# Decoder layer with parallel state-space and attention branches and feed-forward block

A Trainium2 kernel in raw Bass, and a series of changes to it. Each change is traced through the code, then its result is given.

SP streams weight units into a ring of `SLOTS = 4` raw buffers; ScalarE makes the high part of each unit, VectorE the low part, and TensorE multiplies both parts with a split activation into PSUM pairs `A` and `B`. A loop over `G = 8` groups projects and convolves the channels of group g while the state-space step of group g - 1 runs between its 20 units, using the PSUM banks from `M` upward. Attention heads, gated merging of the two branches and the feed-forward block follow in the same style. All order between engines comes from counting semaphores such as `lo_ready`, `unit_used`, `pair_free` and `g_ready`, and each engine runs its own instruction stream in program order.

## The inputs

The reference program's inputs, by name, type and shape:

~~~text
x: float32 [1, 256, 2048]
attn_norm_w: float32 [1, 2048]
w_in: float32 [1, 2048, 16960]
ssm_conv_w: float32 [1, 4, 6144]
ssm_conv_b: float32 [1, 6144]
dt_bias: float32 [1, 64]
a_log: float32 [1, 64]
d_skip: float32 [1, 64]
ssm_norm_w: float32 [1, 4096]
attn_sinks: float32 [1, 32]
w_ssm_out: float32 [1, 4096, 2048]
w_attn_out: float32 [1, 2048, 2048]
w_o: float32 [1, 2048, 2048]
ffn_norm_w: float32 [1, 2048]
w_ffn_in: float32 [1, 2048, 11264]
ffn_conv_w: float32 [1, 3, 5632]
ffn_conv_b: float32 [1, 5632]
w_ffn_out: float32 [1, 5632, 2048]
final_norm_w: float32 [2048]
~~~

## The kernel

This version passes the check below. Parts that the changes do not touch are left out, as marked.

~~~python
from contextlib import ExitStack
import concourse.bass as bass
from concourse import mybir
F32 = mybir.dt.float32
F32R = mybir.dt.float32r
ALU = mybir.AluOpType
ACT = mybir.ActivationFunctionType
AX = mybir.AxisListType
ds = bass.ds
P = 128
SEQ = 256
TT = SEQ // P
D = 2048
KD = D // P
DI = 4096
SH, HD = 64, 64
G, NS = 8, 128
HG = SH // G
GW = DI // G
AH, KVH = 32, 4
HK = AH // KVH
FF = 5632
TAPS, FTAPS = 4, 3
EPS = 1e-5
BIG = 3.0e38
C_Z = 0
C_X = C_Z + DI
C_B = C_X + DI
C_C = C_B + G * NS
C_DT = C_C + G * NS
C_Q = C_DT + SH
C_K = C_Q + AH * HD
C_GS = C_K + 2 * KVH * HD
C_GA = C_GS + D
SLOTS = 4
SLOT = 1024
W2 = 256
W5 = 512
U_KV = 0
U_DT = U_KV + 8
U_G, G_UN = U_DT + 1, 20
U_X, X_UN = U_G + G_UN * G, 16
U_Q, Q_UN = U_X + X_UN, 8
U_M, M_UN, M_IT = U_Q + Q_UN * (KVH - 1), 40, D // W5
U_O = U_M + M_UN * M_IT - 8
U_F, F_UN, F_IT = U_O + 32, 8, FF // W2
U_E, E_UN, E_IT = U_F + F_UN * F_IT, 2 * (FF // P) // 2, 2
UNITS = U_E + E_UN * E_IT
KF = FF // P
OUT_COLS = slice(0, 5 * D // 8), slice(5 * D // 8, D)
HEAD_TILES = 2, 4, 5, 7, 9, 11, 13, 15
J_G = 1
J_X = J_G + 5 * G // 2
J_Q = J_X + 1
J_M = J_Q + KVH - 1
J_OA, J_OB = J_M + 2 * M_IT, J_M
H_G = 1
H_X = H_G + 5 * G
H_Q = H_X + 2
H_F = H_Q + 2 * (KVH - 1)
PC = {}
# ... lines 62 to 67 left out
PW = _at
def build(nc, x, params, w_in, w_ssm, w_attn, w_o, w_fi, w_fo, fnorm, out):
# ... lines 70 to 73 left out
    with ExitStack() as ctx:
# ... lines 75 to 98 left out
        KB, NA, NSM = 1024, 48, DI // P
# ... lines 100 to 147 left out
        cum_rows = nc.dram_tensor("cum_rows", (G, HG * SEQ), F32, kind="Internal").ap()
# ... lines 149 to 160 left out
        ps = ctx.enter_context(nc.psum_tensor("ps", [P, 8, 512], F32))
        A, B, M = 0, 2, 4
        def sem(name):
            return ctx.enter_context(nc.semaphore(name))
        raw_landed = [sem(f"raw_landed{i}") for i in range(SLOTS)]
        hi_ready, lo_ready, unit_used = sem("hi_ready"), sem("lo_ready"), sem("unit_used")
        pair_free = {A: sem("pair_a_free"), B: sem("pair_b_free")}
        x_landed = [sem(f"x_landed{j}") for j in range(4)]
        h1_landed = [sem(f"h1_landed{t}") for t in range(TT)]
        norm_landed, par_landed, fw_landed = sem("norm_landed"), sem("par_landed"), sem("fw_landed")
        ident_ready, consts_ready, squares_done = sem("ident_ready"), sem("consts_ready"), sem("squares_done")
        mean_ready, rstd_ready = sem("mean_ready"), sem("rstd_ready")
        panel_added, rb_ready, rt_turned = sem("panel_added"), sem("rb_ready"), sem("rt_turned")
        norm_turned, uh_ready, u_ready = sem("norm_turned"), sem("uh_ready"), sem("u_ready")
        dt_abs, dt_exp, dt_done, dt_turned, dtt_ready = (sem("dt_abs"), sem("dt_exp"), sem("dt_done"),
                                                         sem("dt_turned"), sem("dtt_ready"))
        cum_done, acol_ready, cum_stored = sem("cum_done"), sem("acol_ready"), sem("cum_stored")
        k_turned, kdup_ready, k_cur, v_cur = sem("k_turned"), sem("kdup_ready"), sem("k_cur"), sem("v_cur")
        q_scaled = sem("q_scaled")
        scores_done, logits_done, max_ready = sem("scores_done"), sem("logits_done"), sem("max_ready")
        exps_done, probs_ready, probs_turned, pt_ready = (sem("exps_done"), sem("probs_ready"),
                                                          sem("probs_turned"), sem("pt_ready"))
        pv_done, attn_out = sem("pv_done"), sem("attn_out")
        sv_ready, z_scaled, rows_landed, rows_used = sem("sv_ready"), sem("z_scaled"), sem("rows_landed"), sem("rows_used")
        conv_first, conv_done, sz_ready = sem("conv_first"), sem("conv_done"), sem("sz_ready")
        decay_ready, x_turned, g_ready = sem("decay_ready"), sem("x_turned"), sem("g_ready")
        y_done, y_skipped, y_gated, y_squared = sem("y_done"), sem("y_skipped"), sem("y_gated"), sem("y_squared")
        y_summed, y_meaned, y_mean_ready, y_rstd = sem("y_summed"), sem("y_meaned"), sem("y_mean_ready"), sem("y_rstd")
        y_spread, y_rt, y_kept = sem("y_spread"), sem("y_rt"), sem("y_kept")
        ah_ready, al_ready = sem("ah_ready"), sem("al_ready")
        half_kept, cs_ready = sem("second_half_kept"), sem("cs_ready")
        sgs_ready, sga_ready = sem("sgs_ready"), sem("sga_ready")
        merged, m_turned, mh_ready, ml_ready = sem("merged"), sem("m_turned"), sem("mh_ready"), sem("ml_ready")
        gs_ready, fconv_first, fconv_done, gelu_ready = (
            sem("gs_ready"), sem("fconv_first"), sem("fconv_done"), sem("gelu_ready"))
        ht_ready, hh_ready, hl_ready = sem("ht_ready"), sem("hh_ready"), sem("hl_ready")
        tile0_done = sem("tile0_done")
        y_final, out_written = (sem("y_final_vector"), sem("y_final_scalar")), sem("out_written")
        def pcol(name, i=0, n=1):
            return par[:, ds(i + PC[name], n)]
        block = ctx.enter_context(nc.Block())
        @block.sync
        def _(sp):
            def load_x(j):
                for t in range(TT):
                    c = slice(j * W5, (j + 1) * W5)
                    sp.dma_start(x_tok[:, t, c], x_v[t][:, c]).then_inc(x_landed[j], 16)
            def load(s, d, src, kt, w):
                if s >= SLOTS:
                    sp.wait_ge(lo_ready, d + (s - SLOTS + 1))
                dst = raw[:, s % SLOTS, 0:kt * w].rearrange("p (k n) -> p k n", k=kt)
                return sp.dma_start(dst, src)
            def stream(s, d, name, k0, kt, c, w):
                load(s, d, wv[name][:, k0:k0 + kt, ds(c, w)], kt, w).then_inc(raw_landed[s % SLOTS], 16)
            def columns(s, d, name, c, k):
                for i in range(k // 4):
                    stream(s + i, d, name, 4 * i, 4, c, W2)
            def rows(s, d, name, c, k):
                for i in range(k // 2):
                    stream(s + i, d, name, 2 * i, 2, c, W5)
            load_x(0)
            sp.dma_start(par[:, 0:KD], params[:, 0:KD]).then_inc(norm_landed, 16)
            def keys(i):
                stream(U_KV + i, 0, "in", 2 * i, 2, C_K, W5)
# ... lines 225 to 235 left out
            def group(g, d):
                for i in range(4):
                    stream(U_G + i, d, "in", 8 * (i % 2), 8, g * NS + (C_B, C_C)[i // 2], P)
                columns(U_G + 4, d, "in", g * GW + C_X, KD)
                columns(U_G + 8, d, "in", g * GW + (C_X + W2), KD)
                columns(U_G + 12, d, "in", g * GW + C_Z, KD)
            def group_end(g, d):
                columns(U_G + 16, d, "in", g * GW + (C_Z + W2), KD)
            def row_load(g):
                sp.dma_start(rows_b[:].rearrange("p h c n -> p (h c n)"),
                             cum_rows[g:g + 1, :].to_broadcast([P, HG * SEQ])).then_inc(rows_landed, 16)
            group(0, 0)
            sp.wait_ge(acol_ready, 1)
            sp.dma_start(cum_rows.rearrange("g (h n) -> (g h) n", h=HG), act_rows[:]).then_inc(cum_stored, 16)
            group_end(0, 0)
            sp.wait_ge(cum_stored, 16)
# ... lines 252 to 263 left out
            def merge_block(d, n):
                rows(U_M, d, "ssm", n, DI // P)
                rows(U_M + 16, d, "in", n + C_GA, KD)
                rows(U_M + 24, d, "attn", n, KD)
# ... lines 268 to 291 left out
        def _(po):
# ... lines 293 to 319 left out
            def root(n, t0=0, t1=TT):
                po.wait_ge(mean_ready, n)
                po.tensor_tensor(rstd[:, t0:t1], ssum[:, t0:t1], neghalf[:, t0:t1], ALU.pow).then_inc(rstd_ready, 1)
            root(1)
            def y_root(k):
                po.wait_ge(y_mean_ready, k + 1)
                po.tensor_tensor(rstd[:], ssum[:], neghalf[:], ALU.pow).then_inc(y_rstd, 1)
            with po.Fori(0, G) as g:
                y_root(g)
            def k_static(h):
                po.tensor_copy(kcur[:], kdup[:, ds(h, 1), :].rearrange("p a n -> p (a n)")).then_inc(k_cur, 1)
            def v_static(h):
                po.tensor_copy(vcur[:], vtok[:, :, ds(h * HD, HD)]).then_inc(v_cur, 1)
            def q_scaled_in(j, pair, n):
                po.wait_ge(pair_free[pair], n)
                q = qT[:, 2 * j:2 * j + 2, :]
                po.tensor_tensor(q, q, rt[:, None, :].to_broadcast([P, 2, SEQ]), ALU.mult).then_inc(q_scaled, 1)
# ... lines 337 to 352 left out
        def _(act):
            def hi_of(s, d):
                act.wait_ge(raw_landed[s % SLOTS], d * 4 + 16 * (s // SLOTS + 1))
                if s >= SLOTS:
                    act.wait_ge(unit_used, d + (s - SLOTS + 1))
                act.activation(hi[:, s % SLOTS, :], raw[:, s % SLOTS, :], ACT.Copy).then_inc(hi_ready, 1)
            def half_keep(pair, done):
                act.wait_ge(unit_used, done)
                act.activation(hb[:], ps[:, pair:pair + 2, SEQ:2 * SEQ], ACT.Copy).then_inc(half_kept, 1)
            def x_squares(t, j):
# ... lines 363 to 367 left out
            def tile_hi(name, base, k):
                act.wait_ge(norm_turned, base + k + 1)
                act.activation(uHL[:, k, 0, :], ps[:, M + k % 4, 0:SEQ], ACT.Identity,
                               scale=pcol(name, k)).then_inc(uh_ready, 1)
            def norm_hi(name, base, panel):
                for k in range(4 * panel, 4 * panel + 4):
                    tile_hi(name, base, k)
# ... lines 375 to 387 left out
            def dt_keep():
                act.wait_ge(unit_used, U_DT + 1)
                act.activation(hb[0:SH, 0], ps[0:SH, M + 1, SEQ:2 * SEQ], ACT.Copy)
                act.activation(hb[0:SH, 1], ps[SH:P, M + 1, 0:SEQ], ACT.Copy).then_inc(half_kept, 1)
# ... lines 392 to 396 left out
            def att_exps(h, i):
                act.wait_ge(max_ready, h * 4 + (i + 1))
                S = stat[:, i]
# ... lines 400 to 405 left out
            def att_turned(h, i):
                act.wait_ge(probs_turned, h * 4 + (i + 1))
                act.activation(pT[:, i % 2], ps[:, M + 2:M + 4, :].rearrange("p b n -> p (b n)")[:, 0:6 * P],
                               ACT.Copy).then_inc(pt_ready, 1)
            def att_keep(h, i):
                act.wait_ge(pv_done, h * 4 + (i + 1))
                act.activation(acts[:, ds(h * 4 + (NSM + i), 1), :].rearrange("p a n -> p (a n)"),
                               ps[:, M + 3, SEQ:2 * SEQ], ACT.Copy).then_inc(attn_out, 1)
            def att_side(h, u, older=True, newer=True):
                if u == 1 and older:
                    att_keep(h - 1, 1)
# ... lines 417 to 430 left out
                if u == 7 and newer:
                    att_keep(h, 0)
                    att_turned(h, 1)
                    att_exps(h, 2)
            def conv_start(n, tiles):
                act.wait_ge(cs_ready, n)
                for i, (slot, ch) in enumerate(tiles):
# ... lines 438 to 440 left out
            def silu_conv(k):
                act.wait_ge(conv_done, k * 3 + 3)
                act.activation(sv[:].rearrange("p a n -> p (a n)"), cv[:].rearrange("p a n -> p (a n)"),
                               ACT.Silu).then_inc(sv_ready, 1)
            def silu_gate(k):
                act.wait_ge(z_scaled, k * 2 + 2)
                act.activation(szb[:], szb[:], ACT.Silu).then_inc(sz_ready, 1)
# ... lines 448 to 453 left out
            def decays(k):
                act.drain()
                for c in (0, 2):
                    act.activation(dec[:, :, c, :], dec[:, :, c, :], ACT.Exp, scale=-1.0)
            def cross_decays(k):
                for h in range(HG):
                    last = act.activation(dec[:, h, 1, :], rows_b[:, h, 1, :], ACT.Exp,
                                          bias=acol[:, 2, ds(k * HG + h, 1)])
                last.then_inc(decay_ready, 1)
            def rows_done(k):
                act.wait_ge(decay_ready, k + 1)
                act.sem_inc(rows_used, 1)
            def y_squares(k):
                act.wait_ge(y_gated, k + 1)
                act.activation(ysq[:], y[:], ACT.Square).then_inc(y_squared, 1)
            def group(g, odd, it, body):
                def release(q):
                    act.wait_ge(pair_free[(A, B)[(5 * odd + q) % 2]], it * 5 + ((5 * odd + q) // 2 + J_G + 1))
                def second(q, done):
                    release(q - 1)
                    half_keep((A, B)[(5 * odd + q) % 2], done)
                for u in range(G_UN):
                    hi_of(U_G + u, g * G_UN)
                    if u == 2 and not (isinstance(g, int) and g == 0):
                        second(-1, g * G_UN + U_G)
                    if u in (6, 10, 14, 18):
                        second(u // 4 - 1, g * G_UN + (U_G + u // 4 * 4))
                    if u == 7:
                        conv_start(g * 3 + 1, ((4, g + 32), (5, g + 40)))
                    if u == 11:
                        conv_start(g * 3 + 2, ((0, g * 4), (1, g * 4 + 1)))
                    if u == 15:
                        conv_start(g * 3 + 3, ((2, g * 4 + 2), (3, g * 4 + 3)))
                    body(u)
            def ssd_side(k, u, at_squares=16):
                if u == 0:
                    drops(k, 0)
                if u == 1:
                    drops(k, 1)
                if u == 2:
                    silu_conv(k)
                if u == 4:
                    silu_gate(k)
                if u == 5:
                    decays(k)
                    cross_decays(k)
                if u == 6:
                    rows_done(k)
                if u == at_squares:
                    y_squares(k)
            def keys_side(u):
# ... lines 505 to 508 left out
                if u == 1:
                    act.wait_ge(unit_used, U_DT)
                    act.wait_ge(rb_ready, 1)
                    for t in range(TT):
# ... lines 513 to 528 left out
            with act.Fori(1, G // 2) as it:
                for odd in range(2):
                    g = it * 2 + odd
                    group(g, odd, it, lambda u: ssd_side(g - 1, u))
            def gate(dst, pair, done, ready):
                act.wait_ge(unit_used, done)
                for t in range(TT):
                    act.activation(dst[:, t, :], ps[:, pair + t, :], ACT.Sigmoid,
# ... lines 537 to 549 left out
            def q_second(h):
                act.wait_ge(pair_free[A], h + J_Q)
                half_keep(B, h * Q_UN + U_Q)
            def q_block(h, body, older=True):
                for u in range(Q_UN):
                    hi_of(U_Q + u, h * Q_UN)
# ... lines 556 to 575 left out
            def merge_gates(d, u):
                if u == 26:
                    gate(sga, B, d + (U_M + 24), sga_ready)
            def next_gate(d, u):
                if u == 2:
                    gate(sgs, B, d + U_M, sgs_ready)
            def attn_hi(i):
                act.activation(aHa[:, 4 * i:4 * i + 4, :], acts[:, NSM + 4 * i:NSM + 4 * i + 4, :],
                               ACT.Copy).then_inc(ah_ready, 1)
# ... lines 585 to 607 left out
            def merged_hi(i):
                act.wait_ge(m_turned, i + 1)
                act.activation(mH[:, 4 * i:4 * i + 4, :], ps[:, M:M + 4, 0:SEQ],
                               ACT.Copy).then_inc(mh_ready, 1)
# ... lines 612 to 646 left out
            def gelu(f):
                act.wait_ge(fconv_done, f + 1)
                act.activation(gv[:], gv[:], ACT.Gelu).then_inc(gelu_ready, 1)
            def h_hi(f):
                act.wait_ge(ht_ready, f + 1)
                act.activation(hH[:, ds(f * 2, 2), :], ht[:], ACT.Copy).then_inc(hh_ready, 1)
            def gate_half(f):
                act.wait_ge(pair_free[B], f + J_OB)
                half_keep(A, f * F_UN + (U_F + 4))
            def value_half(f):
                act.wait_ge(pair_free[A], f + (J_OA + 1))
                half_keep(B, f * F_UN + (U_F + F_UN))
# ... lines 659 to 701 left out
        def _(ve):
            def lo_of(s, d):
                ve.wait_ge(hi_ready, d + (s + 1))
                ve.tensor_tensor(lo[:, s % SLOTS, :], raw[:, s % SLOTS, :], hi[:, s % SLOTS, :].bitcast(F32),
                                 ALU.subtract).then_inc(lo_ready, 1)
            def mean(n, t0=0, t1=TT):
                ve.tensor_reduce(ssum[:, t0:t1, None], ss[:, t0:t1, 0:n], op=ALU.add, axis=AX.X)
                ve.drain()
                ve.tensor_scalar(ssum[:, t0:t1], ssum[:, t0:t1], 1.0 / D, EPS, ALU.mult, ALU.add).then_inc(mean_ready, 1)
# ... lines 711 to 715 left out
            def norm_lo(name, base, panel):
                for k in range(4 * panel, 4 * panel + 4):
                    tile_lo(name, base, k)
# ... lines 719 to 726 left out
            def spread(n):
                ve.wait_ge(rstd_ready, n)
                ve.tensor_copy(rb[:], rstd[:, :, None].to_broadcast([P, TT, P])).then_inc(rb_ready, 1)
            def take_rt(n):
                ve.wait_ge(rt_turned, n)
                ve.tensor_copy(rt[:], ps[:, M, 0:SEQ])
                ve.drain()
            def halves(dst, pair, n):
                ve.wait_ge(half_kept, n)
                ve.tensor_tensor(dst, ps[:, pair:pair + 2, 0:SEQ], hb[:], ALU.add).then_inc(pair_free[pair], 1)
            def scaled(dst, pair, n):
                halves(dst, pair, n)
                ve.drain()
                return ve.tensor_tensor(dst, dst, rt[:, None, :].to_broadcast([P, 2, SEQ]), ALU.mult)
# ... lines 741 to 749 left out
            W = lambda i: dtw[:, i, :]
# ... lines 751 to 776 left out
            def atanh_terms(*ns):
                for n in ns:
                    ve.scalar_tensor_tensor(out=W(5), in0=W(5), scalar=1.0 / n, in1=W(4), op0=ALU.add, op1=ALU.mult)
                    ve.drain()
# ... lines 781 to 787 left out
            def dt_side(u):
# ... lines 789 to 799 left out
                if u == 13:
                    ve.wait_ge(dt_turned, 1)
                    ve.tensor_copy(dtt[:].rearrange("p a c n -> p (a c n)"), ps[:, M, 0:2 * TT * SH]).then_inc(dtt_ready, 1)
                if u == 17:
                    skips = par[:, PC["d_skip"]:PC["d_skip"] + SH].rearrange("p (i j) -> p i j", j=2)
# ... lines 805 to 807 left out
            def pairs(t):
                return t.rearrange("p (j b) -> p j b", b=2)
            def att_logits(h, i):
                S = stat[:, i]
# ... lines 812 to 827 left out
            def att_probs(h, i):
                S = stat[:, i]
# ... lines 830 to 836 left out
                ve.tensor_tensor(lg[:, i, :, P:3 * P], lg[:, i, :, P:3 * P], r[:, :, 1:2].to_broadcast([P, 2, 2 * P]),
                                 ALU.mult).then_inc(probs_ready, 1)
            def att_first(h, u, older=True):
                if u in (0, 2) and older:
                    att_probs(h - 1, 2 + u // 2)
                if u in (4, 6):
                    att_probs(h, u // 2 - 2)
            def att_side(h, u, older=True):
                if u == 0 and older:
                    att_logits(h - 1, 3)
                if u in (2, 4, 6):
                    att_logits(h, u // 2 - 1)
            def conv_scaled(pair, n):
                scaled(cs[:], pair, n).then_inc(cs_ready, 1)
            def conv_rest(n0, tiles):
                ve.wait_ge(conv_first, n0 + 2)
                for tap in range(TAPS - 1):
                    sh = TAPS - 1 - tap
                    for i, (slot, ch) in enumerate(tiles):
                        last = ve.scalar_tensor_tensor(out=cv[:, slot, sh:SEQ], in0=cs[:, i, 0:SEQ - sh],
                                                       scalar=pcol("conv_w", ch * TAPS + tap), in1=cv[:, slot, sh:SEQ],
                                                       op0=ALU.mult, op1=ALU.add)
                        if tap == TAPS - 2 and i == 1:
                            last.then_inc(conv_done, 1)
                    ve.drain()
            def gate_scaled_z(g, odd, it, j):
                scaled(szb[:, 2 * j:2 * j + 2, :], (A, B)[(5 * odd + 3 + j) % 2], g * 5 + (H_G + 4 + j)).then_inc(z_scaled, 1)
            def group(g, odd, it, body):
                for u in range(G_UN):
                    lo_of(U_G + u, g * G_UN)
                    if u == 2 and not (isinstance(g, int) and g == 0):
                        gate_scaled_z(g - 1, 1 - odd, it, 1)
                    if u in (6, 10, 14):
                        conv_scaled((A, B)[(5 * odd + u // 4 - 1) % 2], g * 5 + (H_G + u // 4))
                    if u == 7:
                        conv_rest(g * 6, ((4, g + 32), (5, g + 40)))
                    if u == 11:
                        conv_rest(g * 6 + 2, ((0, g * 4), (1, g * 4 + 1)))
                    if u == 15:
                        conv_rest(g * 6 + 4, ((2, g * 4 + 2), (3, g * 4 + 3)))
                    body(u)
                    if u == 18:
                        gate_scaled_z(g, odd, it, 0)
            def heads(t):
                return t.rearrange("p (h d) -> p h d", h=HG)
            def bc(t):
                return t[:, :, None].to_broadcast([P, HG, HD])
            def ssd_inputs(k):
                ve.wait_ge(x_turned, k + 1)
                ve.tensor_tensor(cbm[:].rearrange("p a n -> p (a n)"), ps[:, M, 0:3 * P],
                                 masks[:].rearrange("p a n -> p (a n)"), ALU.mult)
                for c in range(TT):
                    ve.tensor_tensor(heads(xd[:, c, :]), heads(ps[:, M + 1 + c, :]), bc(dtt[:, 0, c, ds(k * HG, HG)]),
                                     ALU.mult)
            def ssd_blocks(k, half):
                if half == 0:
                    ve.wait_ge(decay_ready, k + 1)
                d = dec[:, 4 * half:4 * half + 4].rearrange("p h c n -> p h (c n)")
                m = cbm[:].rearrange("p c n -> p (c n)")[:, None, :].to_broadcast([P, 4, 3 * P])
                ve.tensor_tensor(d, d, m, ALU.mult).then_inc(g_ready, 1)
            def ssd_skip(k):
                ve.wait_ge(y_done, k + 1)
                for i in range(4):
                    o = (i % 2) * SEQ
                    last = ve.scalar_tensor_tensor(out=y[:, i, :], in0=sv[:, i, :], scalar=dch[:, ds(k * 4 + i, 1)],
                                                   in1=ps[:, M + 1 + i // 2, o:o + SEQ], op0=ALU.mult, op1=ALU.add)
                last.then_inc(y_skipped, 1)
            def ssd_gate(k):
                ve.wait_ge(sz_ready, k + 1)
                ve.tensor_tensor(y[:], y[:], szb[:], ALU.mult).then_inc(y_gated, 1)
            def ssd_sum(k):
                ve.wait_ge(y_squared, k + 1)
                ve.tensor_reduce(ysum[:, :, None], ysq[:].rearrange("p i n -> p n i"), op=ALU.add, axis=AX.X) \
                    .then_inc(y_summed, 1)
            def ssd_mean(k):
                ve.wait_ge(y_meaned, k + 1)
                ve.tensor_scalar(ssum[:], ps[:, M + 3, SEQ:SEQ + TT], EPS, None, ALU.add).then_inc(y_mean_ready, 1)
            def ssd_spread(k):
                ve.wait_ge(y_rstd, k + 1)
                ve.tensor_copy(rb[:], rstd[:, :, None].to_broadcast([P, TT, P])).then_inc(y_spread, 1)
            def ssd_scale(k):
                ve.wait_ge(y_rt, k + 1)
                for i in range(4):
                    last = ve.scalar_tensor_tensor(out=acts[:, ds(k * 4 + i, 1), :].rearrange("p a n -> p (a n)"),
                                                   in0=y[:, i, :], scalar=pcol("ssm_norm", k * 4 + i),
                                                   in1=ps[:, M + 3, 0:SEQ], op0=ALU.mult, op1=ALU.mult)
                last.then_inc(y_kept, 1)
            STEPS = dict(inputs=5, low=8, high=9, skip=12, gate=13, sum=17, mean=19)
            def ssd_side(k, u, at=STEPS, older=True):
                if u == 0 and older:
                    ssd_spread(k - 1)
                if u == 3 and older:
                    ssd_scale(k - 1)
                if u == at["inputs"]:
                    ve.drain()
                    ssd_inputs(k)
                    ve.drain()
                if u == at["low"]:
                    ssd_blocks(k, 0)
                if u == at["high"]:
                    ssd_blocks(k, 1)
                if u == at["skip"]:
                    ssd_skip(k)
                    ve.drain()
                if u == at["gate"]:
                    ssd_gate(k)
                if u == at["sum"]:
                    ssd_sum(k)
                if u == at["mean"]:
                    ssd_mean(k)
            group(0, 0, 0, dt_side)
            group(1, 1, 0, lambda u: ssd_side(0, u, older=False))
            with ve.Fori(1, G // 2) as it:
                for odd in range(2):
                    g = it * 2 + odd
                    group(g, odd, it, lambda u: ssd_side(g - 1, u))
            LAST_STEPS = dict(inputs=5, low=7, high=8, skip=11, gate=12, sum=13, mean=15)
            for u in range(X_UN):
                lo_of(U_X + u, 0)
                if u == 2:
                    gate_scaled_z(G - 1, 1, 0, 1)
                ssd_side(G - 1, u, LAST_STEPS)
                if u == 6:
                    halves(qT[:, 0:2, :], A, H_X + 1)
                if u == 10:
                    halves(qT[:, 2:4, :], B, H_X + 2)
            ssd_spread(G - 1)
            def q_first(h, u):
                if u == 6:
                    ve.wait_ge(scores_done, h * 4 + 2)
                    halves(qT[:, 0:2, :], A, h * 2 + (H_Q + 1))
            def q_rest(h, u):
                if u == 2:
                    ve.wait_ge(scores_done, h * 4)
                    halves(qT[:, 2:4, :], B, h * 2 + H_Q)
            def branch_lo(n, dst, src, h):
                ve.wait_ge(ah_ready, n)
                ve.tensor_tensor(dst, src, h.bitcast(F32), ALU.subtract).then_inc(al_ready, 1)
            for u in range(Q_UN):
                att_first(0, u, older=False)
                lo_of(U_Q + u, 0)
                if u == 1:
# ... lines 979 to 991 left out
            def merge_ssm(m, d, u):
                if u == 18:
                    ve.wait_ge(unit_used, d + (U_M + 16))
                    ve.wait_ge(sgs_ready, m * TT + TT)
                    ve.tensor_tensor(mraw[:, :, ds(m * W5, W5)], ps[:, A:A + 2, :], sgs[:], ALU.mult) \
                        .then_inc(pair_free[A], 1)
            def merge_attn(m, done):
                ve.wait_ge(unit_used, done)
                ve.wait_ge(sga_ready, m * TT + TT)
                ve.tensor_tensor(sga[:], ps[:, A:A + 2, :], sga[:], ALU.mult).then_inc(pair_free[A], 1)
# ... lines 1002 to 1030 left out
            def merged_lo(i):
                ve.wait_ge(mh_ready, i + 1)
                ve.tensor_tensor(mL[:, 4 * i:4 * i + 4, :], ps[:, M:M + 4, 0:SEQ],
                                 mH[:, 4 * i:4 * i + 4, :].bitcast(F32), ALU.subtract).then_inc(ml_ready, 1)
# ... lines 1035 to 1046 left out
            def add_panel(done, pair, j):
                ve.wait_ge(unit_used, done)
                cols = slice(j * W5, (j + 1) * W5)
                ve.tensor_tensor(h1[:, :, cols], h1[:, :, cols], ps[:, pair:pair + 2, :], ALU.add).then_inc(panel_added, 1)
# ... lines 1051 to 1069 left out
            def gate_scaled(f):
                scaled(gs[:], A, f * 2 + (H_F + 1)).then_inc(gs_ready, 1)
# ... lines 1072 to 1131 left out
            for t in range(TT):
                if t == 0:
                    ve.wait_ge(tile0_done, 1)
                else:
                    ve.wait_ge(unit_used, UNITS)
                ve.tensor_tensor(h1[:, t, cols], h1[:, t, cols], ps[:, B + t, :], ALU.add).then_inc(panel_added, 1)
                ve.drain()
# ... lines 1139 to 1145 left out
        def _(pe):
            def passes(out, w, x, start, stop):
                pe.matmul(out, w[0], x[0], start=start, stop=False)
                pe.matmul(out, w[0], x[1], start=False, stop=False)
                return pe.matmul(out, w[1], x[0], start=False, stop=stop)
            def columns(s, d, pair, k, kt0, kt, w=W2, before=None, after=None):
                pe.wait_ge(lo_ready, d + (s + 1))
                sl = s % SLOTS
                v = [t[:, sl, :].rearrange("p (k n) -> p k n", n=w) for t in (hi, lo)]
                for i in range(kt):
                    kk = kt0 + i
                    if before:
                        before(kk)
                    for c in range(w // P):
                        w_hi, w_lo = [t[:, i, c * P:(c + 1) * P] for t in v]
                        pe.matmul(ps[:, pair + c, :], w_hi, uHL[:, kk].rearrange("p a n -> p (a n)"),
                                  start=kk == 0, stop=False)
                        last = pe.matmul(ps[:, pair + c, 0:SEQ], w_lo, uHL[:, kk, 0, :], start=False, stop=kk == k - 1)
                    if i == kt - 1:
                        last.then_inc(unit_used, 1)
                    if after:
                        after(kk)
            def rows(s, d, pair, xs, k, kt0, tiles=range(TT), before=None, after=None):
                pe.wait_ge(lo_ready, d + (s + 1))
                sl = s % SLOTS
                v = [t[:, sl, :].rearrange("p (k n) -> p k n", n=W5) for t in (hi, lo)]
                for i in range(2):
                    kk = kt0 + i
                    if before:
                        before(kk)
                    for t in tiles:
                        last = passes(ps[:, pair + t, :], [a[:, kk, t * P:(t + 1) * P] for a in xs],
                                      [w[:, i, :] for w in v], kk == 0, kk == k - 1)
                    if i == 1 and TT - 1 in tiles:
                        last.then_inc(unit_used, 1)
                    if after:
                        after(kk)
                return last
            def job(pair, n):
                pe.wait_ge(pair_free[pair], n)
            U = (uHL[:, :, 0, :], uHL[:, :, 1, :])
            def turn_norm(src, base, k):
                if base + k >= 4:
                    pe.wait_ge(u_ready, base + k - 3)
                for t in range(TT):
                    last = pe.transpose(ps[:, M + k % 4, t * P:(t + 1) * P], src[:, t, k * P:(k + 1) * P], ident[:])
                last.then_inc(norm_turned, 1)
            def turn_first(k):
                if k < KD:
                    if k % 4 == 0:
                        pe.wait_ge(x_landed[k // 4], 16 * TT)
                    if k == 0:
                        pe.wait_ge(norm_landed, 16)
                    turn_norm(x_tok, 0, k)
            def turn_rstd(n):
                pe.wait_ge(rb_ready, n)
                for t in range(TT):
                    last = pe.transpose(ps[:, M, t * P:(t + 1) * P], rb[:, t, :], ident[:])
                last.then_inc(rt_turned, 1)
            def keep_busy(n):
                for _ in range(n):
                    pe.transpose(ps[:, B, 0:P], ident[:], ident[:])
            pe.wait_ge(ident_ready, 1)
            keep_busy(13)
# ... lines 1210 to 1212 left out
            for i in range(8):
                rows(U_KV + i, 0, B, U, KD, 2 * i, before=lambda kk: pe.wait_ge(u_ready, kk + 1),
                     after=lambda kk: turn_first(kk + 4))
            pe.wait_ge(lo_ready, U_DT + 1)
            for k in range(KD):
                last = pe.matmul(ps[:, M + 1, :], dt_hl[:, k].rearrange("p a n -> p (a n)"),
                                 uHL[:, k].rearrange("p a n -> p (a n)"), start=k == 0, stop=k == KD - 1)
            last.then_inc(unit_used, 1)
            turn_rstd(1)
            def turn_dt():
# ... lines 1223 to 1244 left out
            def first_head(h):
                return isinstance(h, int) and h == 0
            def scores(h, i):
                if i % 2 == 0:
                    pe.wait_ge(q_scaled, h * 2 + (i // 2 + 1))
                if i == 0:
                    pe.wait_ge(k_cur, h + 1)
                if i or not first_head(h):
                    pe.wait_ge(logits_done, h * 4 + i)
                for blk, cols, keys in ((0, slice(0, P), slice(0, P)), (1, slice(P, 3 * P), slice(0, SEQ))):
                    for j in range(2):
                        r = slice(j * HD, j * HD + HD)
                        last = pe.matmul(ps[:, M + j, cols], qT[r, i, blk * P:(blk + 1) * P], kcur[r, keys],
                                         start=True, stop=True)
                last.then_inc(scores_done, 1)
            def turn_probs(h, i):
                pe.wait_ge(probs_ready, h * 4 + (i + 1))
                if i or not first_head(h):
                    pe.wait_ge(attn_out, h * 4 + i)
                else:
                    pe.wait_ge(y_kept, G)
                for j in range(2):
                    for c in range(3):
                        o = (3 * j + c) * P
                        last = pe.transpose(ps[:, M + 2 + o // 512, o % 512:o % 512 + P],
                                            lg[:, i, j, c * P:(c + 1) * P], ident[:])
                last.then_inc(probs_turned, 1)
            def values(h, i):
# ... lines 1273 to 1275 left out
                for j in range(2):
                    r = slice(j * HD, j * HD + HD)
                    p = pT[:, i % 2, j * 3 * P:(j + 1) * 3 * P]
                    pe.matmul(ps[r, M + 3, SEQ:2 * SEQ], vcur[:, 0, :], p[:, 0:SEQ], start=True, stop=False)
                    last = pe.matmul(ps[r, M + 3, SEQ + P:2 * SEQ], vcur[:, 1, :], p[:, SEQ:3 * P], start=False, stop=True)
                last.then_inc(pv_done, 1)
            def att_before(h, u, older=True):
                if u == 0:
                    if older:
                        values(h - 1, 2)
                    scores(h, 0)
                if u == 1 and older:
                    turn_probs(h - 1, 3)
                if u == 2:
                    if older:
                        values(h - 1, 3)
                    scores(h, 1)
                if u == 3:
                    turn_probs(h, 0)
                if u == 4:
                    values(h, 0)
                    scores(h, 2)
                if u == 5:
                    turn_probs(h, 1)
                if u == 6:
                    values(h, 1)
                    scores(h, 3)
                if u == 7:
                    turn_probs(h, 2)
            def turn_x(k, first=False):
                pe.wait_ge(sv_ready, k + 1)
                if not first:
                    pe.wait_ge(y_skipped, k)
                pe.matmul(ps[:, M, 0:2 * P], sv[:, 4, 0:P], sv[:, 5, :], start=True, stop=True)
                pe.matmul(ps[:, M, 2 * P:3 * P], sv[:, 4, P:SEQ], sv[:, 5, P:SEQ], start=True, stop=True)
                for c in range(TT):
                    for i in range(4):
                        last = pe.transpose(ps[:, M + 1 + c, i * P:(i + 1) * P], sv[:, i, c * P:(c + 1) * P], ident[:])
                last.then_inc(x_turned, 1)
            def y_of(k):
                for i in range(4):
                    if i % 2 == 0:
                        pe.wait_ge(g_ready, k * 2 + (1 + i // 2))
                    for j in range(2):
                        h, r = 2 * i + j, slice(j * HD, (j + 1) * HD)
                        out, c = ps[r, M + 1 + i // 2, (i % 2) * SEQ:(i % 2 + 1) * SEQ], slice(h * HD, (h + 1) * HD)
                        pe.matmul(out, xd[:, 0, c], dec[:, h, 0:2, :].rearrange("p c n -> p (c n)"), start=True, stop=False)
                        last = pe.matmul(out[:, P:SEQ], xd[:, 1, c], dec[:, h, 2, :], start=False, stop=True)
                last.then_inc(y_done, 1)
            def mean_y(k):
                pe.wait_ge(y_summed, k + 1)
                for t in range(TT):
                    last = pe.matmul(ps[:, M + 3, SEQ + t:SEQ + t + 1], ysum[:, t * P:(t + 1) * P], inv_w[:, 0:1],
                                     start=True, stop=True)
                last.then_inc(y_meaned, 1)
            def turn_root(k):
                pe.wait_ge(y_spread, k + 1)
                for t in range(TT):
                    last = pe.transpose(ps[:, M + 3, t * P:(t + 1) * P], rb[:, t, :], ident[:])
                last.then_inc(y_rt, 1)
            def ssd_after(k, u, older=True, at=(2, 9, 16)):
                if u == 0 and older:
                    turn_root(k - 1)
                if u == at[0]:
                    turn_x(k, not older)
                if u == at[1]:
                    y_of(k)
                if u == at[2]:
                    mean_y(k)
            def keys_after(u):
                if u == 1:
                    turn_keys()
                if u == 9:
                    turn_dt()
                if u == 12:
                    cumulate()
            def group(g, odd, it, after):
                for u in range(G_UN):
                    q = 5 * odd + u // 4
                    pair = (A, B)[q % 2]
                    if u % 4 == 0:
                        job(pair, it * 5 + (q // 2 + J_G))
                    if u < 4:
                        columns(U_G + u, g * G_UN, pair + u // 2, KD, 8 * (u % 2), 8, w=P)
                    else:
                        columns(U_G + u, g * G_UN, pair, KD, 4 * (u % 4), 4)
                    after(u)
            group(0, 0, 0, keys_after)
            pe.wait_ge(kdup_ready, 1)
            pe.wait_ge(acol_ready, 1)
            group(1, 1, 0, lambda u: ssd_after(0, u, older=False))
            with pe.Fori(1, G // 2) as it:
                for odd in range(2):
                    g = it * 2 + odd
                    group(g, odd, it, lambda u: ssd_after(g - 1, u))
            def quarter(s, d, u, pair, n):
                if u == 0:
                    job(pair, n)
                columns(s + u, d, pair, KD, 4 * u, 4)
            def eighth(s, d, u, pair, xs=U, k=KD):
                rows(s + u, d, pair, xs, k, 2 * u)
# ... lines 1377 to 1395 left out
            SSM, ATT = (aHs, aL[:, 0:NSM, :]), (aHa, aL[:, NSM:NA, :])
            def merge(d, m, u, first=False):
                if u == 0:
                    job(A, m * 2 + J_M)
# ... lines 1400 to 1463 left out
            for u in range(F_UN):
# ... lines 1465 to 1472 left out
                columns(U_F + u, 0, (A, B)[u // 4], KD, 4 * (u % 4), 4,
                        before=(lambda kk: pe.wait_ge(u_ready, KD + kk + 1)) if u == 3 else None)
            with pe.Fori(1, F_IT) as f:
                for u in range(F_UN):
# ... lines 1477 to 1499 left out
def kernel(**inputs):
# ... lines 1501 to 1503 left out
    a = {n: np.ascontiguousarray(v) for n, v in inputs.items()}
    def channels(v, tiles):
        return v.reshape(tiles, P, -1).transpose(1, 0, 2).reshape(P, -1)
    def heads(v):
        return np.concatenate([v.reshape(SH, 1), np.zeros((P - SH, 1), np.float32)])
    params = np.ascontiguousarray(np.concatenate([
# ... lines 1510 to 1520 left out
    args = [nc.dram_tensor(n, v.shape, mybir.dt.from_np(v.dtype), kind="ExternalInput").ap() for n, v in feeds.items()]
    out = nc.dram_tensor("out", (SEQ, D), F32, kind="ExternalOutput").ap()
# ... lines 1523 to 1526 left out
~~~

## The check

Each version is built for the chip and then run in the instruction-level simulator with its race detector on. The run must end, and the outputs must be finite and agree with the reference within bounds. A version can fail by a data race (a PSUM bank conflict among them), a semaphore race, a deadlock, NaN or inf, wrong values, a read of memory that it has not written, or a refusal by the build. The simulator fills memory that was never written with NaN and refuses most reads of bytes that still belong to an earlier tile.

## Change 1, to the kernel above

~~~diff
--- before.py
+++ after.py
@@ -36,6 +36,7 @@
 SLOT = 1024
 W2 = 256
 W5 = 512
+B32 = 32
 U_KV = 0
 U_DT = U_KV + 8
 U_G, G_UN = U_DT + 1, 20
@@ -183,7 +184,7 @@
         pv_done, attn_out = sem("pv_done"), sem("attn_out")
         sv_ready, z_scaled, rows_landed, rows_used = sem("sv_ready"), sem("z_scaled"), sem("rows_landed"), sem("rows_used")
         conv_first, conv_done, sz_ready = sem("conv_first"), sem("conv_done"), sem("sz_ready")
-        decay_ready, x_turned, g_ready = sem("decay_ready"), sem("x_turned"), sem("g_ready")
+        decay_ready, bc_done, g_ready = sem("decay_ready"), sem("bc_done"), sem("g_ready")
         y_done, y_skipped, y_gated, y_squared = sem("y_done"), sem("y_skipped"), sem("y_gated"), sem("y_squared")
         y_summed, y_meaned, y_mean_ready, y_rstd = sem("y_summed"), sem("y_meaned"), sem("y_mean_ready"), sem("y_rstd")
         y_spread, y_rt, y_kept = sem("y_spread"), sem("y_rt"), sem("y_kept")
@@ -881,12 +882,18 @@
                 return t.rearrange("p (h d) -> p h d", h=HG)
             def bc(t):
                 return t[:, :, None].to_broadcast([P, HG, HD])
+            def x_turn(k, q):
+                ve.wait_ge(sv_ready, k + 1)
+                src = sv[q * B32:(q + 1) * B32, 0:4, :].rearrange("p i (c n) -> p i c n", c=TT)
+                for j in range(P // B32):
+                    dst = xd[j * B32:(j + 1) * B32, :, :].rearrange("p c (i n) -> p i c n", i=4)
+                    ve.transpose(dst[:, :, :, q * B32:(q + 1) * B32], src[:, :, :, j * B32:(j + 1) * B32])
             def ssd_inputs(k):
-                ve.wait_ge(x_turned, k + 1)
+                ve.wait_ge(bc_done, k + 1)
                 ve.tensor_tensor(cbm[:].rearrange("p a n -> p (a n)"), ps[:, M, 0:3 * P],
                                  masks[:].rearrange("p a n -> p (a n)"), ALU.mult)
                 for c in range(TT):
-                    ve.tensor_tensor(heads(xd[:, c, :]), heads(ps[:, M + 1 + c, :]), bc(dtt[:, 0, c, ds(k * HG, HG)]),
+                    ve.tensor_tensor(heads(xd[:, c, :]), heads(xd[:, c, :]), bc(dtt[:, 0, c, ds(k * HG, HG)]),
                                      ALU.mult)
             def ssd_blocks(k, half):
                 if half == 0:
@@ -921,12 +928,14 @@
                                                    in0=y[:, i, :], scalar=pcol("ssm_norm", k * 4 + i),
                                                    in1=ps[:, M + 3, 0:SEQ], op0=ALU.mult, op1=ALU.mult)
                 last.then_inc(y_kept, 1)
-            STEPS = dict(inputs=5, low=8, high=9, skip=12, gate=13, sum=17, mean=19)
+            STEPS = dict(inputs=6, low=8, high=9, skip=12, gate=13, sum=17, mean=19)
             def ssd_side(k, u, at=STEPS, older=True):
                 if u == 0 and older:
                     ssd_spread(k - 1)
                 if u == 3 and older:
                     ssd_scale(k - 1)
+                if 3 <= u < 7:
+                    x_turn(k, u - 3)
                 if u == at["inputs"]:
                     ve.drain()
                     ssd_inputs(k)
@@ -950,7 +959,7 @@
                 for odd in range(2):
                     g = it * 2 + odd
                     group(g, odd, it, lambda u: ssd_side(g - 1, u))
-            LAST_STEPS = dict(inputs=5, low=7, high=8, skip=11, gate=12, sum=13, mean=15)
+            LAST_STEPS = dict(inputs=6, low=7, high=8, skip=11, gate=12, sum=13, mean=15)
             for u in range(X_UN):
                 lo_of(U_X + u, 0)
                 if u == 2:
@@ -1302,16 +1311,13 @@
                     scores(h, 3)
                 if u == 7:
                     turn_probs(h, 2)
-            def turn_x(k, first=False):
+            def b_dot_c(k, first=False):
                 pe.wait_ge(sv_ready, k + 1)
                 if not first:
                     pe.wait_ge(y_skipped, k)
                 pe.matmul(ps[:, M, 0:2 * P], sv[:, 4, 0:P], sv[:, 5, :], start=True, stop=True)
-                pe.matmul(ps[:, M, 2 * P:3 * P], sv[:, 4, P:SEQ], sv[:, 5, P:SEQ], start=True, stop=True)
-                for c in range(TT):
-                    for i in range(4):
-                        last = pe.transpose(ps[:, M + 1 + c, i * P:(i + 1) * P], sv[:, i, c * P:(c + 1) * P], ident[:])
-                last.then_inc(x_turned, 1)
+                pe.matmul(ps[:, M, 2 * P:3 * P], sv[:, 4, P:SEQ], sv[:, 5, P:SEQ], start=True, stop=True) \
+                    .then_inc(bc_done, 1)
             def y_of(k):
                 for i in range(4):
                     if i % 2 == 0:
@@ -1337,7 +1343,7 @@
                 if u == 0 and older:
                     turn_root(k - 1)
                 if u == at[0]:
-                    turn_x(k, not older)
+                    b_dot_c(k, not older)
                 if u == at[1]:
                     y_of(k)
                 if u == at[2]:
~~~

The change replaces the TensorE transposes of `sv` into `ps` with 32x32 VectorE transposes in `x_turn` that write `xd`, which `ssd_inputs` then scales in place. Two things are to be checked: whether every block `x_turn` writes to `xd` is correctly placed and complete before `ssd_inputs` reads it, and whether `y_of` of the previous group has finished reading `xd` before `x_turn` overwrites it.

`x_turn(k, q)` runs at steps 3 to 6 with q from 0 to 3, after `ve.wait_ge(sv_ready, k + 1)`. Call q reads partitions 32q to 32q + 31 of `sv` tiles 0 to 3. For each j, columns 32j of both chunks go to partitions 32j of `xd`, columns 32q of every 128-wide tile. The Trainium skill ("VectorE: DVE Perf Modes") describes this transpose as independent 32×32 blocks, so `xd` at partition t, chunk c, column 128i + ch receives `sv[ch, i, 128c + t]`. Sixteen transposes write 16 × 32 × 256 = 131072 elements, which is all of 128 × 2 × 512. At step 6 `x_turn(k, 3)` precedes `ve.drain()` and `ssd_inputs(k)`, under both step tables.

`y_of(k - 1)` increments `y_done` on its last matmul, and matmuls complete in program order (the Trainium skill, "TensorE: Matmul & The Clock Gate"). `ssd_skip(k - 1)` waits for `y_done` k at step 12 of the preceding group, ahead of `x_turn(k, 0)` on VectorE. The old reads are finished, and `y_of(k)` waits for `g_ready` 2k + 1, raised after the scaling.

Verdict: it passes the check.

Result: the version passed the check.

## Change 2, to the kernel above

~~~diff
--- before.py
+++ after.py
@@ -950,7 +950,7 @@
                 for odd in range(2):
                     g = it * 2 + odd
                     group(g, odd, it, lambda u: ssd_side(g - 1, u))
-            LAST_STEPS = dict(inputs=5, low=7, high=8, skip=11, gate=12, sum=13, mean=15)
+            LAST_STEPS = dict(inputs=6, low=7, high=8, skip=11, gate=12, sum=13, mean=15)
             for u in range(X_UN):
                 lo_of(U_X + u, 0)
                 if u == 2:
~~~

The change moves `ssd_inputs` of the last group from step 5 to step 6 of the `X_UN` loop. Two things are to be checked: whether `cbm` and `xd` are written before `ssd_blocks` at step 7 and `y_of` use them, and whether no engine must get past a wait on VectorE's later work before `x_turned` can reach the count `ssd_inputs` waits for.

At step 6 VectorE runs `lo_of(U_X + 6, 0)`, then `ssd_side(G - 1, 6, LAST_STEPS)`, then `halves(qT[:, 0:2, :], A, H_X + 1)`. `ssd_inputs(7)` therefore writes `cbm` and both chunks of `xd` inside step 6, followed by `ve.drain()`. `ssd_blocks(7, 0)` stands in step 7 and only it raises `g_ready` to 15, the count `y_of(7)` waits for before its first matmul. Both buffers are complete for both readers.

`ssd_inputs(7)` waits for `x_turned` 8. `turn_x(7)` itself needs `sv_ready` 8 and `y_skipped` 7. `silu_conv(7)` needs `conv_done` 24, which is three per group over eight groups, and `ssd_skip(6)` ran at step 12 of group 7, so VectorE has supplied both before the `X_UN` loop. The move lets exactly one VectorE piece, `lo_of(U_X + 6, 0)`, run ahead of the `x_turned` wait; every later piece, `halves` on `A` included, was behind that wait already. What VectorE supplies to the `hi_ready` count that `lo_of` needs stands ahead of `ssd_inputs` in its program order, so that count cannot hang on it. No new circle arises.

Verdict: it passes the check.

Result: the version passed the check.

## Change 3, on top of change 1

~~~diff
--- before.py
+++ after.py
@@ -959,7 +959,7 @@
                 for odd in range(2):
                     g = it * 2 + odd
                     group(g, odd, it, lambda u: ssd_side(g - 1, u))
-            LAST_STEPS = dict(inputs=6, low=7, high=8, skip=11, gate=12, sum=13, mean=15)
+            LAST_STEPS = dict(inputs=5, low=7, high=8, skip=11, gate=12, sum=13, mean=15)
             for u in range(X_UN):
                 lo_of(U_X + u, 0)
                 if u == 2:
~~~

The change moves `ssd_inputs` of the last group from step 6 to step 5 and leaves the steps of `x_turn` as they are. Two things are to be checked: whether all four `x_turn` quarters of `xd` are written before `ssd_inputs` scales them, and whether `xd` holds only scaled values when `y_of(G - 1)` reads it.

In the last loop `if 3 <= u < 7:` runs `x_turn(7, 0)` to `x_turn(7, 3)` at steps 3, 4, 5 and 6. With `inputs=5`, step 5 runs `x_turn(7, 2)` and then `ssd_inputs(7)`. At that moment columns 0 to 95 of each 128-wide tile of `xd` hold the new transpose. Columns 96 to 127 still hold the scaled values of group 6, so the memory is written but one quarter is stale, and the multiplication by `dtt` is spent on it.

At step 6 `x_turn(7, 3)` writes columns 96 to 127 of all four tiles in both chunks with plain `sv` values. No later line multiplies them by `dtt`. `ssd_blocks(7, 0)` follows at step 7 and raises `g_ready` to 15, which lets `y_of(7)` read `xd`. Its slice for head h = 2i + j covers columns 64h to 64h + 63, so channels 32 to 63 of heads 1, 3, 5 and 7 enter the matmuls without their time step. The last group's `y` is wrong in those channels, and the wrong values pass through `acts` into the output.

Verdict: it gives wrong values.

Result: the version gave wrong values.

~~~text
output 0 (1, 256, 2048): relative error 2.070e-01 (under 2e-2 is asked for); farthest at (0, 246, 1907): 11.894098281860352 for 22.41080093383789
~~~

## Change 4, to the kernel above

~~~diff
--- before.py
+++ after.py
@@ -921,7 +921,7 @@
                                                    in0=y[:, i, :], scalar=pcol("ssm_norm", k * 4 + i),
                                                    in1=ps[:, M + 3, 0:SEQ], op0=ALU.mult, op1=ALU.mult)
                 last.then_inc(y_kept, 1)
-            STEPS = dict(inputs=5, low=8, high=9, skip=12, gate=13, sum=17, mean=19)
+            STEPS = dict(inputs=6, low=8, high=9, skip=12, gate=13, sum=17, mean=19)
             def ssd_side(k, u, at=STEPS, older=True):
                 if u == 0 and older:
                     ssd_spread(k - 1)
~~~

The change moves `ssd_inputs` from step 5 to step 6 for every group that uses `STEPS`. Two things are to be checked: whether the waits in `conv_scaled`, now ahead of `ssd_inputs` at step 6, can be met without anything `ssd_inputs` produces, and whether `cbm` and `xd` are complete before `ssd_blocks` and `y_of` read them.

In group g, step 6 runs `lo_of`, then `conv_scaled`, then `ssd_inputs(k)` with k = g - 1. `conv_scaled` waits for `half_kept` 5g + 2. ScalarE gives that count in `second(0, ...)` after `unit_used` 20g + 13, the first four units of the group. Before its fourth unit TensorE passes `turn_x(k)`, which needs `sv_ready` k + 1 and, from its second call on, `y_skipped` k. These come from `conv_done` 3k + 3, raised in the preceding group, and from `ssd_skip(k - 1)` at that group's step 12. The fourth unit's `lo_ready` is raised at step 3. All that VectorE supplies to these counts stands ahead of `ssd_inputs(k)` in its program order, so none of them depends on it, and the wait is met.

`ssd_inputs(k)` is followed by `ve.drain()` at step 6; `ssd_blocks(k, 0)` and `ssd_blocks(k, 1)` read `cbm` at steps 8 and 9. They raise `g_ready` to 2k + 1 and 2k + 2, and `y_of(k)` waits for the first before reading `xd` or overwriting banks `M + 1` and `M + 2`. `conv_scaled` touches only `cs`, `hb`, `rt` and pairs `A` and `B`, so the operands in banks `M` to `M + 2` survive until step 6.

Verdict: it passes the check.

Result: the version passed the check.

## Change 5, on top of change 1

~~~diff
--- before.py
+++ after.py
@@ -928,7 +928,7 @@
                                                    in0=y[:, i, :], scalar=pcol("ssm_norm", k * 4 + i),
                                                    in1=ps[:, M + 3, 0:SEQ], op0=ALU.mult, op1=ALU.mult)
                 last.then_inc(y_kept, 1)
-            STEPS = dict(inputs=6, low=8, high=9, skip=12, gate=13, sum=17, mean=19)
+            STEPS = dict(inputs=5, low=8, high=9, skip=12, gate=13, sum=17, mean=19)
             def ssd_side(k, u, at=STEPS, older=True):
                 if u == 0 and older:
                     ssd_spread(k - 1)
~~~

The change moves `ssd_inputs` from step 6 to step 5 for the groups that use `STEPS`, while `x_turn` keeps its steps. Two things are to be checked: whether `xd` holds all four transposed quarters of `sv` when `ssd_inputs` multiplies it by `dtt`, and whether nothing writes `xd` between that multiplication and the reads in `y_of`.

The first call is k = 0, in `group(1, 1, 0, lambda u: ssd_side(0, u, older=False))`. `x_turn(0, q)` runs at steps 3, 4, 5 and 6 for q = 0, 1, 2 and 3, and call q fills columns 32q to 32q + 31 of each 128-wide tile of `xd`. With `inputs=5`, `ssd_inputs(0)` runs in step 5 directly after `x_turn(0, 2)`. Three of four quarters exist then. Columns 96 to 127 of every tile have had no writer, because no earlier group has run the state-space step. The line `heads(xd[:, c, :]), heads(xd[:, c, :])` reads all 512 columns of chunk 0, so it reads 4 × 32 = 128 columns that were never written.

The second place holds another fault. At step 6 `x_turn(k, 3)` stores plain transposed values over the same columns, after the multiplication and before `ssd_blocks(k, 0)` at step 8 raises `g_ready` for `y_of(k)`. A chip would discard the undefined products there and suffer from the missing `dtt` factor. The unwritten read comes first, one step before that overwrite.

Verdict: it reads memory that it has not written, or goes out of bounds.

Result: the version read memory that it had not written, or went out of bounds.

~~~text
RuntimeError: Attempt to read data for sbuf tensor xd_90 (id: 47) accessed memory that's partially uninitialized
~~~
